# A change to a kernel

A Trainium2 kernel in raw Bass. Each change is traced through the code before it is run; then its result is given, and at the end why.

## The inputs

From the reference program:

~~~python
D_MODEL = 1024
BATCH = 1
SEQ = 256
DEPTH = 2
CTX_LEN = 256
GRID_W = 64
W_FOURIER = D_MODEL // 2
N_FOURIER_GROUPS = 4
W_SSM = D_MODEL // 2
SSM_GROUP = 16
N_SSM_GROUPS = W_SSM // SSM_GROUP
SSM_STATE = 64
DT_MIN = 1e-3
DT_MAX = 1e-1
D_FF = ((8 * D_MODEL // 3 + 255) // 256) * 256
N_EXPERTS = 8
TOP_K = 2
D_FF_EXPERT = 7 * D_MODEL // 2
N_DENSE = (DEPTH + 1) // 2
N_MOE = DEPTH // 2
OFF_SSM = W_FOURIER
OFF_GA = W_FOURIER + W_SSM
OFF_GB = OFF_GA + D_MODEL
IN_COLS = OFF_GB + D_MODEL
EPS = 1e-6
POS_BASE = 10000.0
kernel_name = 'fourier_s5_gated_moe_diffusion_block'
~~~

The reference program's inputs, by name, type and shape:

~~~text
x: float32 [1, 256, 1024]
c: float32 [1, 1024]
ctx: float32 [1, 256, 1024]
c_ctx: float32 [1024]
w_mod: float32 [2, 1024, 6144]
b_mod: float32 [2, 6144]
norm1_g: float32 [2, 1024]
norm2_g: float32 [2, 1024]
w_in: float32 [2, 1024, 3072]
w_four: float32 [2, 512, 1024]
ssm_a_re: float32 [2, 2, 32, 64]
ssm_a_im: float32 [2, 2, 32, 64]
ssm_log_dt: float32 [2, 2, 32]
ssm_b_re: float32 [2, 2, 32, 64, 16]
ssm_b_im: float32 [2, 2, 32, 64, 16]
ssm_c_re: float32 [2, 2, 32, 16, 64]
ssm_c_im: float32 [2, 2, 32, 16, 64]
ssm_d: float32 [2, 512]
w_glu_a: float32 [2, 512, 1024]
w_glu_b: float32 [2, 512, 1024]
w_out: float32 [2, 1024, 1024]
ffn_w_gate: float32 [1, 1024, 2816]
ffn_w_up: float32 [1, 1024, 2816]
ffn_w_down: float32 [1, 2816, 1024]
moe_w_router: float32 [1, 1024, 8]
moe_b_router: float32 [1, 8]
moe_w_gate: float32 [1, 8, 1024, 3584]
moe_w_up: float32 [1, 8, 1024, 3584]
moe_w_down: float32 [1, 8, 3584, 1024]
final_g: float32 [1024]
~~~

## The kernel

This version passes the check below. Parts that the changes do not touch are left out, as marked.

~~~python
from contextlib import ExitStack
import numpy as np
import concourse.bass as bass
from concourse import mybir
F32 = mybir.dt.float32
F32R = mybir.dt.float32r
I32 = mybir.dt.int32
U32 = mybir.dt.uint32
ALU = mybir.AluOpType
ACT = mybir.ActivationFunctionType
AX = mybir.AxisListType
P = 128
D = 1024
KD = D // P
CTX = 256
SEQ = 256
NT = CTX + SEQ
DEPTH = 2
WF = 512
MB = WF // P
CHUNK = 8
NCH = NT // CHUNK
ST = 64
SG = 16
FF = 2816
FB = FF // P
PARTS = (12, 10)
NE = 8
FE = 3584
FCH = FE // 512
EPS = 1e-6
RING = 3
MRING = 3
SLOT = 4096
PLACES = KD // 2 * (SEQ // 64 + 64)
NLAG = 2 * CHUNK - 1
GW = NLAG * SG
ADA_TILES = 12 * DEPTH
MOD_BATCH = (4, 8, 12, ADA_TILES)
FFN_MOD = 12
MOD_TILE = (0, 1, 2, 3, 4, 5, 7, 10, 11, 12, 13, 14)
MOD_BEHIND = (1, 2, 3, 4, 5, 6, 7, 10, 12, 13, 14, 15)
PAIR_TILE = (2, 4, 6, 11, 13, 15)
ROWS_TILE = (4, 11, 15)
ITS = 2 * MB
NBP = 5
# ... lines 47 to 61 stand in the diff
    a = 2 * np.pi * np.outer(p, p) / P
    s = 1.0 / np.sqrt(float(SEQ * P))
    c[:, C_CS:C_CS + P] = np.cos(a) * s
    c[:, C_CS + P:C_CS + 2 * P] = np.sin(a) * s
    t = np.arange(SEQ)
    b = 2 * np.pi * (np.outer(t, t) % SEQ) / SEQ
    c[:, C_CN:C_CN + 512] = np.cos(b).reshape(2, P, SEQ).transpose(1, 0, 2).reshape(P, 512)
    c[:, C_SN:C_SN + 512] = -np.sin(b).reshape(2, P, SEQ).transpose(1, 0, 2).reshape(P, 512)
    for j in range(2):
        c[:, C_MC + j] = p // ST == j
    c[:, C_SEL:C_SEL + 8] = (p[:, None] % 32) == np.arange(8)[None, :]
    return c
def positions():
    t = np.arange(SEQ)
    q = D // 4
    omega = (1.0 / (np.float32(10000.0) ** (np.arange(q, dtype=np.float32) / np.float32(q)))).astype(np.float32)
    ar = (t // 64).astype(np.float32)[:, None] * omega
    ac = (t % 64).astype(np.float32)[:, None] * omega
    e = np.concatenate([np.sin(ar), np.cos(ar), np.sin(ac), np.cos(ac)], axis=-1).astype(np.float32)
    e = e.T.reshape(KD, P, SEQ).transpose(1, 0, 2)
    rows, cols = e[:, 0:KD // 2, ::64].reshape(P, -1), e[:, KD // 2:KD, 0:64].reshape(P, -1)
    return np.concatenate([rows, cols], axis=1)
def program(nc, a, out, bps, cks, gds, uds, yds):
    top = ExitStack()
    with top:
        def sem(name):
            return top.enter_context(nc.semaphore(name))
        def sb(stack, name, shape, dt=F32):
            return stack.enter_context(nc.sbuf_tensor(name, shape, dt))
        ps = top.enter_context(nc.psum_tensor("ps", [P, 8, 512], F32))
        con = sb(top, "con", [P, C_N])
        hT = sb(top, "hT", [P, KD, NT])
        modv = sb(top, "modv", [P, DEPTH, 48, 2])
        bmod = sb(top, "bmod", [P, DEPTH, 48])
        gains = sb(top, "gains", [P, 5, KD])
        nsc = sb(top, "nsc", [P, 4, KD, 2])
        rms = sb(top, "rms", [P, NT])
        epst = sb(top, "epst", [P, 1])
        pick = sb(top, "pick", [P, 15])
        L8 = sb(top, "L8", [P, 3, 32])
        wrt = sb(top, "wrt", [P, KD, NE])
        brt = sb(top, "brt", [P, NE])
        dskip = sb(top, "dskip", [P, DEPTH, MB])
        mrow = sb(top, "mrow", [P, 512])
# ... lines 106 to 112 stand in the diff
        inputs_in = sem("inputs_in")
        placed = sem("placed")
        table_in = sem("table_in")
        raw_in = sem("raw_in")
        ahead_in = [sem(f"ahead_in{i}") for i in range(2)]
        params_in = sem("params_in")
        landed = [sem(f"landed{i}") for i in range(RING)]
        dve_step = sem("dve_step")
        act_step = sem("act_step")
        silu_c_ready = sem("silu_c_ready")
        mod_bank_zero = sem("mod_bank_zero")
        mod_rows_done = sem("mod_rows_done")
        mod_step = sem("mod_step")
        mod_rows_taken = sem("mod_rows_taken")
        mod_cols_done = sem("mod_cols_done")
        mod_cols_taken = sem("mod_cols_taken")
        bbar_ready = sem("bbar_ready")
        powers_made = sem("powers_made")
        bw_stored = [sem(f"bw_stored{i}") for i in range(2)]
        c_made = sem("c_made")
        b_masked = sem("b_masked")
        cw_stored = [sem(f"cw_stored{i}") for i in range(6)]
        lags_done = sem("lags_done")
        g_made = sem("g_made")
        g_stored = sem("g_stored")
        u_stored = sem("u_stored")
        pack_in = sem("pack_in")
        toep_in = sem("toep_in")
        y_stored = [sem(f"y_stored{i}") for i in range(2)]
        ys_in = sem("ys_in")
        sq_ready = sem("sq_ready")
        root_ready = sem("root_ready")
        inv_ready = sem("inv_ready")
        a_block = sem("a_block")
# ... lines 147 to 290 left out
            same = [j for j in range(i) if slot_at[j] == slot]
            slot_at.append(slot)
            use_at.append(len(same) + 1)
            before_at.append(same[-1] if same else None)
        last_use = {}
        for l in range(DEPTH):
            last_use.update({("w_in", l, 1): ("u", l, 3), ("w_in", l, 0): ("f", l, 3),
                             ("w_in", l, 2): ("ga", l, 3), ("w_in", l, 3): ("ga", l, 7),
                             ("w_in", l, 4): ("gb", l, 3), ("w_in", l, 5): ("gb", l, 7),
                             ("w_four", l, 0): ("ya", l, 7), ("w_glu_b", l, 0): ("glub", l, 7),
                             ("w_glu_a", l, 0): ("glua", l, 7), ("w_out", l, 0): ("out", l, 3),
                             ("w_out", l, 1): ("out", l, 7)})
            last_use.update({("bp", l, h): ("E", l, 2 * h + 1, 1) for h in range(2)})
            last_use.update({("ck", l, mh): ("Y", l, mh, 1) for mh in range(2)})
            for n in range(FB // 2):
                last_use[("ffn_gu", l, n)] = ("up", l, 2 * n + 1)
            for n in range(4):
                for part in range(2):
                    last_use[("ffn_down" + str(part), l, n)] = ("down" + str(part), l, 2 * n + 1)
        moe_order = [("gate", 0), ("up", 0)]
        for c in range(1, FCH):
            moe_order += [("gate", c), ("up", c), ("down", c - 1)]
        moe_order += [("down", FCH - 1)]
        moe_at = {k: i for i, k in enumerate(moe_order)}
        def tile_src(key):
            n, l, i = key
            if n == "mod":
                return a["w_mod"][i]
            if n in ("w_in", "w_out"):
                return a[n][l, i]
            if n in ("w_four", "w_glu_a", "w_glu_b"):
                return a[n][l]
            if n[:3] == "ffn":
                return a[n][i]
# ... lines 325 to 330 stand in the diff
        lows.close()
# ... lines 332 to 338 stand in the diff
        zt = sb(mix, "zt", [P, CHUNK, 2, 32])
        lam1 = sb(mix, "lam1", [P, 2, 2 * 32])
        wv = sb(mix, "wv", [P, 2, 2 * 32])
        raw = sb(mix, "raw", [P, 2, 2, 32, SG])
        tmp = sb(mix, "tmp", [P, 32 * SG])
        masks = ExitStack()
        LBs = [sb(masks, f"LB{i}", [P, 4, 2, 32]) for i in range(ITS)]
        masks.close()
        later = ExitStack()
        aT2 = sb(later, "aT2", [P, KD, SEQ])
        later.close()
        mixed = ExitStack()
        Gh = sb(mixed, "Gh", [P, KD, SEQ], F32R)
        mixed.close()
        BP0 = sb(mix, "BP0", [P, 2, 4, P])
        BWs = sb(mix, "BWs", [P, 4, 2, P])
        mixed_low = ExitStack()
        Gl = sb(mixed_low, "Gl", [P, KD, NT], F32R)
        mixed_low.close()
        G = sb(mix, "G", [P, KD, NT])
        pack_lows = ExitStack()
        packl = sb(pack_lows, "packl", [P, MB, NT], F32R)
        pack_lows.close()
        pack = sb(mix, "pack", [P, MB, NT])
        out_high = ExitStack()
        OHs = sb(out_high, "OHs", [P, 2, SLOT], F32R)
        out_high.close()
        out0_high = ExitStack()
        sb(out0_high, "below", [P, 2048])
        OW = sb(out0_high, "OW", [P, 2, SLOT], F32R)
        out0_high.close()
        blocks_first = ExitStack()
        GA0 = sb(blocks_first, "GA0", [P, D], F32R)
        sb(blocks_first, "left0", [P, SLOT - D])
        GAs = [sb(blocks_first, f"GA{i + 1}", [P, D], F32R) for i in range(4)]
# ... lines 374 to 376 left out
        GH0 = sb(blocks_second, "GH0", [P, D], F32R)
        sb(blocks_second, "left2", [P, 512])
        GH2 = sb(blocks_second, "GH2", [P, D], F32R)
        GH1 = sb(blocks_second, "GH1", [P, D], F32R)
        blocks_second.close()
        blocks_four = ExitStack()
        sb(blocks_four, "left5", [P, SLOT])
        FHs = [sb(blocks_four, f"FH{i}", [P, 512], F32R) for i in range(8)]
        blocks_four.close()
        GR = sb(mix, "GR", [P, 2 * SLOT])
        G2 = GR[:, 0:SLOT].rearrange("p (k t) -> p k t", k=KD)
        R3 = GR[:, SLOT:2 * SLOT]
        Q = R3.rearrange("p (a m c) -> p a m c", a=4, m=4)
        par = ExitStack()
        zi = sb(par, "zi", [P, 2, 2 * 32])
        ldt = sb(par, "ldt", [P, 2 * 32])
        zs = sb(par, "zs", [P, 14, 2 * 32])
        zint = sb(par, "zint", [P, 2 * 32], I32)
        par.close()
        four_lows = ExitStack()
        uFl = sb(four_lows, "uFl", [P, MB, NT], F32R)
        four_lows.close()
        uF = sb(mix, "uF", [P, MB, NT])
        prep = ExitStack()
        BPh = [sb(prep, f"BPh{i}", [P, 2, 4, P]) for i in range(NBP - 1)]
        prep.close()
        turns = ExitStack()
        BW1 = sb(turns, "BW1", [P, 4, 2, P])
        turns.close()
        reads = ExitStack()
        sb(reads, "under", [P, 1024])
        CWh = [sb(reads, f"CWh{i}", [P, 2, 4, (CHUNK + 1) * SG]) for i in range(2)]
        reads.close()
        out_high2 = ExitStack()
# ... lines 411 to 417 stand in the diff
        GH4 = sb(blocks_third, "GH4", [P, D], F32R)
        sb(blocks_third, "left4", [P, cw_ - D])
        GH5 = sb(blocks_third, "GH5", [P, D], F32R)
        blocks_third.close()
        BLOCKS = [("ga", 0, m) for m in range(2, 8)] + [("f", 0, m) for m in range(4)] + [("gb", 0, m) for m in range(8)]
        BLOCK_HIGH = [GA0] + [GAs[i % 4] for i in range(9)] + [GH0, GH1, GH2, GH1, GH4, GH5, GH4, GH5]
        GATES = BLOCKS.index(("gb", 0, 0))
        work = ExitStack()
        CWs = [sb(work, f"CW{i}", [P, 2, 4, (CHUNK + 1) * SG]) for i in range(2)]
        CWs += [GR[:, SLOT - i * cw_:SLOT - i * cw_ + cw_].rearrange("p (r g c) -> p r g c", r=2, g=4) for i in (1, 2)]
        CWs += CWh
        Gs = sb(work, "Gs", [P, 2, GW])
# ... lines 430 to 435 stand in the diff
        BPa = [aT[:, 2 * i:2 * i + 2, :].rearrange("p k (h g c) -> p (k h g c)", h=1, g=4)
               .rearrange("p (r g c) -> p r g c", r=2, g=4) for i in range(4)]
        def powers_buffer(l, n):
            if l == 0:
                return BPs[n % NBP][:]
            return BPa[n - 2] if 2 <= n < 6 else BP0[:]
        GLU_HIGH = ([FHs[4 + m][:] for m in range(4)] + [FHs[m][:] for m in range(4)]
                    + [aTh0[:, m, :] for m in range(4)] + [FHs[m][:] for m in range(4)])
        GLU_TILE = ("w_glu_b", "w_glu_a")
        FOUR_HIGH = [aTh0[:, 4 + m, :] for m in range(4)] + [FHs[m][:] for m in range(4)]
        def block_weights(i):
            name, _, m = BLOCKS[i]
            key = ("w_in", 0, {"ga": 2 + m // 4, "f": 0, "gb": 4 + m // 4}[name])
            return key, slice(P * (m % 4), P * (m % 4) + P)
        pack4 = pack[:].rearrange("p m (g c) -> p m g c", g=8)
        sg = sb(mid, "sg", [P, 2, NT])
        ffn_whole = ExitStack()
        hid = sb(ffn_whole, "hid", [P, max(PARTS), NT])
        ffn_whole.close()
        squares = ExitStack()
        SQ = sb(squares, "SQ", [P, KD, NT])
        squares.close()
        ffn = ExitStack()
        hidl = sb(ffn, "hidl", [P, max(PARTS), NT], F32R)
        acc = sb(ffn, "acc", [P, 2, 2, 512])
        sb(ffn, "gap", [P, 256])
        FWH1 = sb(ffn, "FWH1", [P, SLOT], F32R)
        aTh = sb(ffn, "aTh", [P, KD, NT], F32R)
        hidh0 = sb(ffn, "hidh0", [P, 8, NT], F32R)
        FWH = [sb(ffn, "FWH0", [P, SLOT], F32R), FWH1]
        hidh1 = sb(ffn, "hidh1", [P, max(PARTS) - 8, NT], F32R)
        ffn.close()
        mid.close()
        early.close()
        moe = ExitStack()
        XGh = sb(moe, "XGh", [P, KD, 2 * P], F32R)
        XGl = sb(moe, "XGl", [P, KD, 2 * P], F32R)
        hTh = sb(moe, "hTh", [P, 2, 4, P], F32R)
        hTl = sb(moe, "hTl", [P, 2, 4, P], F32R)
        mring = [sb(moe, f"mring{i}", [P, SLOT]) for i in range(MRING)]
        WH = [sb(moe, f"WH{i}", [P, SLOT], F32R) for i in range(2)]
# ... lines 477 to 482 stand in the diff
        mif = sb(moe, "mif", [P, 2, 8])
        wt = sb(moe, "wt", [P, 2, 4])
        oh = sb(moe, "oh", [P, 2, 2, NE])
        sel = sb(moe, "sel", [P, 2, NE])
        comb = sb(moe, "comb", [P, 2, NE + 2])
# ... lines 488 to 501 stand in the diff
        tail.close()
        mlanded = [sem(f"mlanded{i}") for i in range(MRING)]
        down_done = sem("down_done")
        logits_done = sem("logits_done")
        weights_exp = sem("weights_exp")
        top_ready = sem("top_ready")
        sel_ready = sem("sel_ready")
        rank_done = sem("rank_done")
        rank_ready = sem("rank_ready")
        count_ready = sem("count_ready")
        ftok_done = sem("ftok_done")
        ftok_high = sem("ftok_high")
        ftok_low = sem("ftok_low")
        onehot_ready = sem("onehot_ready")
        wtok_ready = sem("wtok_ready")
        last_done = sem("last_done")
        last_added = sem("last_added")
        last_squared = sem("last_squared")
        last_sums = sem("last_sums")
        last_inverse = sem("last_inverse")
        last_spread = sem("last_spread")
        misc_done = sem("misc_done")
        misc_taken = [sem(f"misc_taken{i}") for i in range(2)]
        misc_high = sem("misc_high")
        tile_done = sem("tile_done")
        high_done = sem("high_done")
        low_done = sem("low_done")
        gate_taken = sem("gate_taken")
        hid_ready = sem("hid_ready")
        ye_ready = sem("ye_ready")
        ye_low = sem("ye_low")
        first_half = sem("first_half")
        block = top.enter_context(nc.Block())
        shared = [("S", j) for j in range(4)] + [("T", c) for c in range(5)] + [("W", 0), ("T", 5)]
# ... lines 536 to 543 left out
        for i_ in range(NE // 2):
            first_pass += [(i_,) + m_ for m_ in misc_order
                           if (i_, m_[0], m_[1]) != (0, 0, "S") and not ((i_, m_[0]) == (NE // 2 - 1, 1) and m_[1] in "WG")]
# ... lines 547 to 572 left out
        def _(sp):
            sp.dma_start(silu_c[:], a["cT"]).then_inc(cond_in, 16)
            sp.dma_start(con[:, 0:C_FIRST], a["con"][:, 0:C_FIRST]).then_inc(con_in, 16)
            def ring_load(key):
# ... lines 577 to 580 left out
                if n == RING:
# ... lines 582 to 584 left out
                    sp.dma_start(con[:, C_FIRST:C_N], a["con"][:, C_FIRST:C_N]).then_inc(inputs_in, 16)
# ... lines 586 to 663 left out
            most = sp.value_load(cnti[0:1, 0:1], min_val=0, max_val=SEQ)
# ... lines 665 to 671 left out
            for q in range(4):
                sp.wait_ge(out_ready, 2 * q + 2)
                sp.dma_start(out[:, 2 * q:2 * q + 2, :], fin[:, 2 * q:2 * q + 2, :]).then_inc(out_stored, 16)
            sp.wait_ge(out_stored, 16 * 4)
        @block.scalar
        def _(act):
# ... lines 678 to 688 left out
            for i in range(4):
                last = nc.scalar.activation(silu4[:, :, i, 2 * i:2 * i + 2], silu_c[:], ACT.Silu)
# ... lines 691 to 701 left out
            def masked(l, n):
# ... lines 703 to 711 left out
                for c in range(2):
                    nc.scalar.activation(LBs[n][:].rearrange("p g r (c h) -> p c r g h", c=2)[:, c],
                                         raw[:, 0, :, c0:c0 + 4, :], ACT.Copy,
                                         scale=con[:, C_MC + c:C_MC + c + 1]).then_inc(b_masked, 1)
            def turned(l, n):
# ... lines 717 to 721 left out
                for r in range(2):
                    bank, free = arrived(act, ("turn", l, n, r))
                    dst = GR[:, SLOT * mh + D * q:SLOT * mh + D * q + D] if l == 0 else BW[:].rearrange("p g r c -> p (g r c)")
                    nc.scalar.activation(dst.rearrange("p (g r c) -> p r g c", g=4, r=2)[:, r],
                                         bank.rearrange("p (g c) -> p g c", g=4), ACT.Copy).then_inc(free, 1)
                if l == 1:
                    for r in range(2):
                        taken(act, ("turn", l, n, r))
                    act.dma_start(bps[mh][:, D * q:D * q + D], BW[:].rearrange("p g r c -> p (g r c)"))\
                        .then_inc(bw_stored[b], 16)
            def store_reads(l, n):
# ... lines 733 to 735 left out
                act.dma_start(cks[2 * l + n // 4][:, D * (n % 4):D * (n % 4) + D].rearrange("p (a c) -> p a c", a=8),
# ... lines 737 to 767 left out
            def root(k, l, n):
                bank, free = arrived(act, (k, l, n))
                rows = slice(ST if (l, n) == (1, 1) else 0, P)
                nc.scalar.activation(rms[rows, 0:P], bank[rows, 0:P], ACT.Sqrt, scale=1.0 / D,
# ... lines 772 to 1030 left out
            def take_weights(pas, i, par, to):
                b, _, u = misc_use(pas, i, ("W", 0), par)
                act.wait_ge(misc_done, u + 1)
                nc.scalar.activation(wslot[:, to:to + 1], ps[:, 6 + b, SEQ:SEQ + 1], ACT.Copy)
                nc.scalar.activation(SelT[:, to, :], ps[:, 6 + b, 0:SEQ], ACT.Copy).then_inc(misc_taken[b], 1)
# ... lines 1036 to 1043 left out
            def outputs_high(h, par):
                nc.scalar.activation(yeh[:, 512 * h:512 * h + 512], ps[:, 4 + h, :], ACT.Copy,
# ... lines 1046 to 1085 left out
            most = act.value_load(cnti[0:1, 0:1], min_val=0, max_val=SEQ)
# ... lines 1087 to 1096 left out
            for m in range(KD):
                act.wait_ge(last_added, m + 1)
                nc.scalar.activation(fin[:, m, :], hT[:, m, CTX:NT], ACT.Square).then_inc(last_squared, 1)
            act.wait_ge(last_sums, 1)
            nc.scalar.activation(rms[0:ST, 0:P], ps[0:ST, 4, 0:P], ACT.Sqrt, scale=1.0 / D,
                                 bias=epst[0:ST, 0:1]).then_inc(root_ready, 1)
        @block.vector
        def _(dve):
# ... lines 1105 to 1145 left out
            V.tensor_tensor(h4[:, 0:half], h4[:, 0:half], aT[:, 0, 0:4 * half].rearrange("p (m r) -> p m r", r=4)
                            .unsqueeze(3).to_broadcast([P, half, 4, 64]), ALU.add)
            link(V.tensor_tensor(h4[:, half:KD], h4[:, half:KD], aT[:, 0, 4 * half:PLACES].rearrange("p (m c) -> p m c", c=64)
                                 .unsqueeze(2).to_broadcast([P, half, 4, 64]), ALU.add))
# ... lines 1150 to 1200 left out
            def power(k0, k1, by):
                cnt_ = k1 - k0 + 1
                A_r, A_i = zt[:, k0 - 1:k1, 0, :], zt[:, k0 - 1:k1, 1, :]
                b_r = zt[:, by - 1:by, 0, :].to_broadcast([P, cnt_, 32])
                b_i = zt[:, by - 1:by, 1, :].to_broadcast([P, cnt_, 32])
# ... lines 1206 to 1219 left out
            def tables(l):
# ... lines 1221 to 1224 left out
                wr, wi = (wv[:, r, 32 * l:32 * l + 32].unsqueeze(2).to_broadcast([P, 32, SG]) for r in range(2))
# ... lines 1226 to 1233 left out
            def spread(l, n, which, dst, ks):
# ... lines 1235 to 1239 left out
                lam_r, lam_i = (z_[:, :, r, :].rearrange("p k g -> p g k").unsqueeze(3).to_broadcast([P, 4, cnt_, SG])
                                for r in range(2))
                v_r, v_i = (raw[:, which, r, c0:c0 + 4, :].unsqueeze(2).to_broadcast([P, 4, cnt_, SG]) for r in range(2))
# ... lines 1243 to 1293 left out
            def lag_rows(l, mh):
# ... lines 1295 to 1301 left out
                for m in range(2):
                    last = V.scalar_tensor_tensor(Gs[:, m, o:o + SG], con[:, C_E16:C_E16 + SG],
# ... lines 1304 to 1306 left out
            def mod_columns(n_):
                lo, hi = (MOD_BATCH[n_ - 1] if n_ else 0), MOD_BATCH[n_]
                dve.wait_ge(mod_cols_done, hi // 4)
                V.tensor_tensor(modf[:, 4 * lo:4 * hi, :],
                                ps[:, 3, 8 * lo:8 * hi].rearrange("p (a c) -> p a c", c=2),
                                bmodf[:, 4 * lo:4 * hi].unsqueeze(2).to_broadcast([P, 4 * (hi - lo), 2]),
# ... lines 1313 to 1335 left out
            def norm_gain(l, n_):
                o = 32 if n_ else 8
                link(V.tensor_scalar(nsc[:, 2 * l + n_], modv[:, l, o:o + 8, :], 1.0, None, ALU.add))
                link(V.tensor_tensor(nsc[:, 2 * l + n_], nsc[:, 2 * l + n_],
                                     gains[:, 2 * l + n_, :].unsqueeze(2).to_broadcast([P, KD, 2]), ALU.mult))
# ... lines 1341 to 1438 left out
            def chunk_powers():
                for s_ in range(4):
                    x = L8[:] if s_ == 0 else chunk_pow[:, s_ - 1]
                    y = chunk_pow[:, s_]
                    V.tensor_tensor(sc1[:, 0, :], x[:, 0, :], x[:, 0, :], ALU.mult)
                    V.tensor_tensor(sc1[:, 1, :], x[:, 1, :], x[:, 1, :], ALU.mult)
                    link(V.tensor_tensor(sc2[:, 0, :], x[:, 0, :], x[:, 1, :], ALU.mult))
                    V.tensor_tensor(y[:, 0, :], sc1[:, 0, :], sc1[:, 1, :], ALU.subtract)
                    V.tensor_scalar(y[:, 1, :], sc2[:, 0, :], 2.0, None, ALU.mult)
                    link(V.tensor_scalar(y[:, 2, :], sc2[:, 0, :], -2.0, None, ALU.mult))
            def context_state():
                for s_ in range(5):
# ... lines 1451 to 1457 left out
                    V.tensor_tensor(t1, first, x[:, 0:1, :].unsqueeze(1).to_broadcast([P, n, 2, 32]), ALU.mult)
                    link(V.tensor_tensor(t2[:, :, ::-1, :], first, x[:, 1:3, :].unsqueeze(1).to_broadcast([P, n, 2, 32]), ALU.mult))
# ... lines 1460 to 1462 left out
            for l in range(DEPTH):
# ... lines 1464 to 1506 left out
                l8r = L8[:, 0:1, :].to_broadcast([P, 2, 32])
# ... lines 1508 to 1510 left out
                def scan(lo, hi):
                    with dve.Fori(lo, hi) as i:
                        for u in range(UN):
# ... lines 1514 to 1517 left out
                            V.tensor_tensor(sc1[:], now, l8r, ALU.mult).then_inc(scan_step, 1)
                            V.tensor_tensor(sc2[:, ::-1, :], now, l8x, ALU.mult).then_inc(scan_step, 1)
                            dve.wait_ge(scan_step, sb0 + i * (4 * UN) + 4 * u + 1)
                            V.tensor_tensor(sc1[:], sc1[:], nxt, ALU.add).then_inc(scan_step, 1)
                            dve.wait_ge(scan_step, sb0 + i * (4 * UN) + 4 * u + 3)
                            V.tensor_tensor(nxt, sc1[:], sc2[:], ALU.add).then_inc(scan_step, 1)
# ... lines 1524 to 1652 left out
            iota = con[:, C_IOTA:C_IOTA + 256]
# ... lines 1654 to 1656 left out
            V.tensor_tensor(sel[:], oh[:, :, 0, :], oh[:, :, 1, :], ALU.add).then_inc(sel_ready, 1)
            dve.wait_ge(sel_ready, 1)
            V.tensor_tensor(wt[:, :, 0:1], mx[:, :, 1:2], mx[:, :, 0:1], ALU.subtract).then_inc(top_ready, 1)
            link(V.tensor_scalar(rank[:, :, 0:NE], sel[:], -4096.0, 4096.0, ALU.mult, ALU.add))
# ... lines 1661 to 1667 left out
            dve.wait_ge(rank_done, 1)
            link(V.tensor_tensor(rank[:, :, 0:NE], rank[:, :, 0:NE], ps[:, 7, 16:32].rearrange("p (a e) -> p a e", a=2), ALU.add))
            link(V.reduce_max(cnt[:], ps[:, 7, 32:40], AX.X))
            def onehot(pas, e):
                slots = iota[:, P * pas:P * pas + P]
                for u in range(2):
                    for t in range(2):
                        last = V.tensor_scalar(S[:, t, P * u:P * u + P], slots, rank[:, t, bass.ds(e + u, 1)], None, ALU.is_equal)
# ... lines 1676 to 1707 left out
            def scatter(pas, i, j, par=0):
                b, _, u = misc_use(pas, i, ("S", j), par)
# ... lines 1710 to 1725 left out
            def outputs_low(h, par):
                V.scalar_tensor_tensor(yel[:, 512 * h:512 * h + 512], ps[:, 4 + h, :], wslot[:, par:par + 1],
                                       yeh[:, 512 * h:512 * h + 512].bitcast(F32),
# ... lines 1729 to 1776 left out
            most = dve.value_load(cnti[0:1, 0:1], min_val=0, max_val=SEQ)
# ... lines 1778 to 1794 left out
            for m in range(KD):
                V.scalar_tensor_tensor(fin[:, m, :], hT[:, m, CTX:NT], gains[:, 4, m:m + 1], ps[:, 5, 0:SEQ],
                                       ALU.mult, ALU.mult).then_inc(out_ready, 1)
        @block.tensor
        def _(pe):
# ... lines 1800 to 1824 left out
            def mod_turn(t):
# ... lines 1826 to 1831 left out
                for q in range(4):
                    last = mm(cols[:, q], mrow[:, P * q:P * q + P],
                              con[:, C_SEL:C_SEL + 8].rearrange("p (t c) -> p t c", c=2), start=True, stop=True)
                last.then_inc(mod_cols_done, 1)
            def turn(l, n):
                b = powers_buffer(l, n)
                pe.wait_ge(powers_made, ITS * l + n + 1)
                for r in range(2):
                    bank = bank_for(pe, ("turn", l, n, r))
                    for g in range(4):
                        last = nc.tensor.transpose(bank[:, P * g:P * g + P], b[:, r, g, :], ident)
# ... lines 1843 to 1900 left out
            def split_four(m):
                bank = bank_for(pe, ("ya", 0, m))
                wh = FOUR_HIGH[m].rearrange("p (k c) -> p k c", k=MB)
                wl = ringl[slot_at[stream_at[("w_four", 0, 0)]]][:].rearrange("p (k c) -> p k c", k=MB)
                pe.wait_ge(four_w_high, m + 1)
                for k in range(MB):
                    mm(bank, wh[:, k, :], aTh0[:, k, :], start=(k == 0), stop=False)
                for k in range(MB):
                    pe.wait_ge(four_rest, k + 1)
                    mm(bank, wh[:, k, :], uFl[:, k, :], start=False, stop=False)
                pe.wait_ge(four_w_low, m + 1)
                for k in range(MB):
                    last = mm(bank, wl[:, k, P * m:P * m + P], aTh0[:, k, :], start=False, stop=(k == MB - 1))
                last.then_inc(dense_done, 1)
            def split_glu(i):
                m = i % 8
                bank = bank_for(pe, (("glub", "glua")[i // 8], 0, m))
                wh = GLU_HIGH[i].rearrange("p (k c) -> p k c", k=MB)
                wl = ringl[slot_at[stream_at[(GLU_TILE[i // 8], 0, 0)]]][:].rearrange("p (k c) -> p k c", k=MB)
                pe.wait_ge(glu_w_high, i + 1)
                for k in range(MB):
                    pe.wait_ge(glu_high, k + 1)
                    mm(bank, wh[:, k, :], aTh0[:, 4 + k, :], start=(k == 0), stop=False)
                for k in range(MB):
                    pe.wait_ge(glu_rest, k + 1)
                    mm(bank, wh[:, k, :], packl[:, k, :], start=False, stop=False)
                pe.wait_ge(glu_w_low, i + 1)
                for k in range(MB):
                    last = mm(bank, wl[:, k, P * m:P * m + P], aTh0[:, 4 + k, :], start=False, stop=(k == MB - 1))
                last.then_inc(dense_done, 1)
            def sums(l, n):
                g0 = 2 if (l, n) == (1, 1) else 0
                bank = bank_for(pe, ("ss", l, n))
                for k in range(KD):
# ... lines 1935 to 1941 stand in the diff
                g0 = 2 if (l, n) == (1, 1) else 0
                rows = slice(32 * g0, P)
                bank = bank_for(pe, ("inv", l, n))
                pe.wait_ge(inv_ready, 2 * l + n + 1)
                for g in range(g0, 4):
                    last = mm(bank[:, P * g:P * g + P], ident[rows, 32 * g:32 * g + 1].to_broadcast([P - 32 * g0, P]),
                              rms[rows, 0:P], start=True, stop=True)
                last.then_inc(dense_done, 1)
            def keep_on(bank, n):
                for _ in range(n):
                    mm(bank[:, 0:256], ident, con[:, 0:256], start=True, stop=True)
            for t in range(2):
                mod_sums(t)
            pe.wait_ge(con_in, 16)
            sums(0, 0)
            mod_sums(2)
            idle_bank = bank_for(pe, ("u", 0, 0))
            keep_on(idle_bank, 8)
            mod_sums(3)
            keep_on(idle_bank, 1)
            mod_turn(3)
            inverse_rows(0, 0)
            keep_on(idle_bank, 5)
            def split_outputs():
                banks = [bank_for(pe, ("out", 1, m)) for m in range(8)]
                highs = [v.rearrange("p (k c) -> p k c", k=KD) for v in (OH0[:], OHs[:, 1, :])]
                lows_ = [ringl[slot_at[stream_at[out_tiles[h]]]][:].rearrange("p (k c) -> p k c", k=KD) for h in range(2)]
                for h in range(2):
                    pe.wait_ge(w_high, len(split_tiles) + h + 1)
                    for k in range(KD):
                        pe.wait_ge(mixed_high, KD + k + 1)
                        for m in range(4):
                            mm(banks[4 * h + m][:, 0:SEQ], highs[h][:, k, P * m:P * m + P], Gh[:, k, :],
                               start=(k == 0), stop=False)
                for h in range(2):
                    pe.wait_ge(w_low, len(split_tiles) + h + 1)
                    for m in range(4):
                        for k in range(KD):
                            mm(banks[4 * h + m][:, 0:SEQ], lows_[h][:, k, P * m:P * m + P], Gh[:, k, :],
                               start=False, stop=False)
                        for k in range(KD):
                            pe.wait_ge(mixed_rest, KD + k + 1)
                            last = mm(banks[4 * h + m][:, 0:SEQ], highs[h][:, k, P * m:P * m + P], Gl[:, k, CTX:NT],
                                      start=False, stop=(k == KD - 1))
                        last.then_inc(dense_done, 1)
            def split_mixed():
                for h in range(2):
                    wh = OW[:, 1 - h, :].rearrange("p (k c) -> p k c", k=KD)
# ... lines 1990 to 2079 left out
            for l in range(DEPTH):
# ... lines 2081 to 2111 left out
                def first_transform():
                    pe.wait_ge(inputs_in, 4 * 16)
                    for m in range(4):
                        taken(pe, ("f", l, m))
                        for t in range(2 * l, 4):
                            product(("dft1", l, m, t), [(uF[:, m, P * t:P * t + P], con[:, C_CS:C_CS + 256])], 256)
                def second_transform():
                    for m in range(4):
                        for s in range(l, 2):
                            pairs = []
                            for k in range(2):
                                t = 2 * s + k
                                taken(pe, ("dft1", l, m, t))
                                pairs += [(Q[:, t, m, 0:P], con[:, C_CN + 256 * k:C_CN + 256 * k + 256]),
                                          (Q[:, t, m, P:2 * P], con[:, C_SN + 256 * k:C_SN + 256 * k + 256])]
# ... lines 2127 to 2268 left out
                            first_hidden()
                        elif part is None:
                            wh, wl = (v.rearrange("p (u k c) -> p u k c", u=2, k=KD) for v in (FWH[i_ % 2][:], low))
                            for m in range(2):
                                for u, n_u in enumerate(("gate", "up")):
                                    split_product((n_u, l, 2 * t + m), wh[:, u, :, P * m:P * m + P],
                                                  wl[:, u, :, P * m:P * m + P], lambda k: aTh[:, k, :], aTl, KD, None, i_ + 1)
                                if m == 0 and i_ in PAIR_TILE:
                                    mod_pair(FFN_MOD + 2 * PAIR_TILE.index(i_) + 1)
                        else:
                            wh, wl = (v.rearrange("p (k c) -> p k c", k=PARTS[part])
                                      for v in (FWH[i_ % 2][:, 0:w_], low))
                            for m in range(2):
                                split_product((name[4:], l, 2 * t + m), wh[:, :, P * m:P * m + P],
                                              wl[:, :, P * m:P * m + P], hidh, hidl, PARTS[part],
                                              part * PARTS[0] if t + m == 0 else None, i_ + 1)
                                if m == 0 and i_ in PAIR_TILE:
                                    mod_pair(FFN_MOD + 2 * PAIR_TILE.index(i_) + 1)
                        if i_ - 1 in ROWS_TILE:
                            mod_turn(FFN_MOD + 4 * ROWS_TILE.index(i_ - 1) + 3)
            for k in range(KD):
                pe.wait_ge(a_ready, (2 * DEPTH - 1) * KD + k + 1)
                for t in range(2):
                    last = mm(ps[:, 7 - t, 0:NE], aT[:, k, CTX + P * t:CTX + P * t + P], wrt[:, k, :],
                              start=(k == 0), stop=(k == KD - 1))
                if k == KD - 1:
                    last.then_inc(logits_done, 1)
                for t in range(2):
                    last = nc.tensor.transpose(ps[:, FTOK_BANK[2 * t + k // 4], P * (k % 4):P * (k % 4) + P],
                                               aT[:, k, CTX + P * t:CTX + P * t + P], ident)
                    if k % 4 == 3:
                        last.then_inc(ftok_done, 1)
            keep_on(idle_bank, 5)
# ... lines 2302 to 2311 stand in the diff
                b, n, _ = misc_use(pas, i, what, par)
                if not (pas == 0 and i == "before" and what in (("G", 0), ("G", 1))):
                    pe.wait_ge(misc_taken[b], n)
                return ps[:, 6 + b, :]
            def gather(pas, i, g, par=0):
                bank = misc(pas, i, ("G", g), par)
                for k in range(2):
                    o = P * (2 * g + k)
                    for n, (f, t) in enumerate(((ftokh, 0), (ftokl, 0), (ftokh, 1), (ftokl, 1))):
                        last = mm(bank[:, 2 * P * k:2 * P * k + 2 * P], f[:, t, o:o + P], S[:, t, :],
                                  start=(n == 0), stop=(n == 3))
                last.then_inc(misc_done, 1)
            def turn_weights(pas, i, par, of):
                bank = misc(pas, i, ("W", 0), par)
                for t in range(2):
                    nc.tensor.transpose(bank[:, P * t:P * t + P], S[:, t, P * of:P * of + P].bitcast(F32), ident)
                for t in range(2):
                    last = mm(bank[:, SEQ:SEQ + 1], S[:, t, P * of:P * of + P].bitcast(F32), wtok[:, t, of:of + 1],
                              start=(t == 0), stop=(t == 1))
                last.then_inc(misc_done, 1)
            def turn_hidden(pas, i, x, c, par):
                bank = misc(pas, i, ("T", c), par)
                pe.wait_ge(hid_ready, x * FCH + c + 1)
                for j in range(4):
                    last = nc.tensor.transpose(bank[:, P * j:P * j + P], hd[:, c % 2, P * j:P * j + P], ident)
                last.then_inc(misc_done, 1)
            def scatter(pas, i, j, par, of):
                bank = misc(pas, i, ("S", j), par)
                for i_ in range(2):
                    m = 2 * j + i_
                    for y, part in enumerate((yeh, yel)):
                        last = mm(bank[:, 256 * i_:256 * i_ + 256], part[:, P * m:P * m + P], SelT[:, of, :],
                                  start=(y == 0), stop=(y == 1))
                last.then_inc(misc_done, 1)
# ... lines 2346 to 2367 left out
            def pair(pas, i):
                for par in range(2):
# ... lines 2370 to 2372 left out
                    for t, (kind, c) in enumerate(moe_order):
                        buf = (par + t) % 2
                        high = x * (2 * TILES) + 2 * t
                        if kind == "down":
                            outs = [(ps[:, 4 + h, :],
                                     [((hTh[:, c % 2, j, :], hTl[:, c % 2, j, :]), D * j + 512 * h)
# ... lines 2379 to 2419 left out
                                        scatter(pas, i, j, par, 1 - par)
                            else:
                                turn_hidden(pas, i, x, c - 1, par)
                        if (kind, c) == ("up", 0) and not head:
                            for j in range(2, 4):
                                scatter(pas, i, j, par, 1 - par)
                        if (kind, c) == ("up", 5) and not at_end(pas, i, par):
                            if par:
                                pe.wait_ge(wtok_ready, i + (NE // 2 * pas + 2))
                            turn_weights(pas, i, par, 1 - par)
                        if (kind, c) == ("up", 6):
                            if par and not at_end(pas, i, par):
                                for g in range(2):
                                    gather(pas, i, g, par)
                if not at_end(pas, i, 1):
                    gathered(pas, i, 1)
            begin(0)
            pe.wait_ge(count_ready, 1)
            most = pe.value_load(cnti[0:1, 0:1], min_val=0, max_val=SEQ)
            gathered(0, "before", 0)
            pairs_of(pe, 0, lambda i: pair(0, i))
            with pe.If(most > P):
                begin(1)
                gathered(1, "before", 0)
                pairs_of(pe, 1, lambda i: pair(1, i))
                pe.wait_ge(ye_low, 4 * NE)
            for j in range(4):
                pe.wait_ge(ye_low, 2 * NE - 1 + j // 2)
                for i_ in range(2):
                    m = 2 * j + i_
                    for y, part in enumerate((yeh, yel)):
                        last = mm(ps[:, j, 256 * i_:256 * i_ + 256], part[:, P * m:P * m + P], SelT[:, 1, :],
                                  start=(y == 0), stop=(y == 1))
                last.then_inc(last_done, 1)
# ... lines 2454 to 2460 stand in the diff
            for g in range(2):
                last = mm(ps[:, 5, P * g:P * g + P], ident[0:ST, 32 * g:32 * g + 1].to_broadcast([ST, P]),
                          rms[0:ST, 0:P], start=True, stop=True)
            last.then_inc(last_spread, 1)
def layout(x, c, ctx, c_ctx, w_mod, b_mod, norm1_g, norm2_g, w_in, w_four, ssm_a_re, ssm_a_im, ssm_log_dt,
           ssm_b_re, ssm_b_im, ssm_c_re, ssm_c_im, ssm_d, w_glu_a, w_glu_b, w_out, ffn_w_gate, ffn_w_up,
           ffn_w_down, moe_w_router, moe_b_router, moe_w_gate, moe_w_up, moe_w_down, final_g):
    def cut(w, rows, cols):
        lead = w.shape[:-2]
        k, n = w.shape[-2:]
        w = w.reshape(*lead, k // P, P, n // cols, cols)
        nl = len(lead)
        w = w.transpose(*range(nl), nl + 2, nl + 1, nl, nl + 3)
        return w.reshape(*lead, n // cols, P, (k // P) * cols)
    def vec(v):
        v = v.reshape(*v.shape[:-1], v.shape[-1] // P, P)
        return np.moveaxis(v, -1, 0)
    r = {"con": constants(), "pos": positions()}
    tok = np.concatenate([ctx[0], x[0]], axis=0)
    r["xT"] = tok.T.reshape(KD, P, NT).transpose(1, 0, 2)
    r["cT"] = np.stack([vec(c_ctx), vec(c[0])], axis=-1)
    r["w_mod"] = cut(w_mod, D, 512).reshape(ADA_TILES, P, SLOT)
    r["bmod"] = vec(b_mod)
    r["gains"] = vec(np.stack([norm1_g[0], norm2_g[0], norm1_g[1], norm2_g[1], final_g]))
    r["w_in"] = cut(w_in, D, 512)
    r["w_out"] = cut(w_out, D, 512)
    for n, w in (("w_four", w_four), ("w_glu_a", w_glu_a), ("w_glu_b", w_glu_b)):
        r[n] = cut(w, WF, D)[:, 0]
    def states(v):
        v = v.reshape(DEPTH, 2, MB, 4, 2, ST, -1).transpose(4, 5, 0, 2, 1, 3, 6)
        return v.reshape(P, DEPTH, 32, -1)
    def both(re, im):
        return np.stack([states(re), states(im)], axis=2)
    r["lam"] = np.stack([states(ssm_a_re), states(ssm_a_im)], axis=1).reshape(P, 2, 2 * 32)
# ... lines 2495 to 2499 left out
    g = cut(ffn_w_gate[0], D, 256)
    u = cut(ffn_w_up[0], D, 256)
# ... lines 2502 to 2506 left out
    r["moe_gate"] = cut(moe_w_gate[0], D, 512).reshape(NE * FCH, P, SLOT)
    r["moe_up"] = cut(moe_w_up[0], D, 512).reshape(NE * FCH, P, SLOT)
    r["moe_down"] = moe_w_down[0].reshape(NE, FCH, 4, P, D).transpose(0, 1, 3, 2, 4).reshape(NE * FCH, P, SLOT)
    return {k: np.ascontiguousarray(v) for k, v in r.items()}
def declare(nc, arrays):
    a = {k: nc.dram_tensor("in_" + k, v.shape, F32, kind="ExternalInput").ap() for k, v in arrays.items()}
    out = nc.dram_tensor("out", (P, KD, SEQ), F32, kind="ExternalOutput").ap()
# ... lines 2514 to 2519 left out
def kernel(**inputs):
# ... lines 2521 to 2527 left out
    return np.ascontiguousarray(y.transpose(1, 0, 2).reshape(D, SEQ).T)[None]
~~~

## The check

Each version is built for the chip and then run in the instruction-level simulator with its race detector on. The run must end, and the outputs must be finite and agree with the reference within bounds. A version can fail by a data race, a semaphore race, a deadlock, NaN or inf, wrong values, a read of memory that it has not written, or a refusal by the build. The simulator fills memory that was never written with NaN and refuses most reads of bytes that still belong to an earlier tile.

## Change 1, to the kernel above

~~~diff
--- before.py
+++ after.py
@@ -47,15 +47,15 @@
 READ_BUF = ((3, 2, 0, 1, 3, 2, 0, 1), (4, 5, 0, 1, 4, 5, 0, 1))
 TURNED = ((0, 1, 2, 4, 6), (3, 5, 7))
 HALF_C = NCH // 2
-C_ID, C_ONE, C_SEL, C_E16, C_MC = 0, 128, 256, 264, 280
-C_FIRST = 282
-C_TRI, C_IOTA, C_CS, C_CN, C_SN = 282, 410, 666, 922, 1434
-C_N = 1946
+C_ID, C_ONE, C_SEL, C_E16, C_MC = 0, 128, 160, 168, 184
+C_FIRST = 186
+C_TRI, C_IOTA, C_CS, C_CN, C_SN = 186, 314, 570, 826, 1338
+C_N = 1850
 def constants():
     c = np.zeros((P, C_N), np.float32)
     p = np.arange(P)
     c[:, C_ID:C_ID + P] = np.eye(P)
-    c[:, C_ONE:C_ONE + P] = 1.0
+    c[:, C_ONE:C_ONE + 32] = 1.0
     c[:, C_TRI:C_TRI + P] = p[:, None] < p[None, :]
     c[:, C_E16:C_E16 + SG] = (p[:, None] % SG) == np.arange(SG)[None, :]
     c[:, C_IOTA:C_IOTA + 256] = np.arange(256)
@@ -106,7 +106,7 @@
         modf = modv[:].rearrange("p l a c -> p (l a) c")
         bmodf = bmod[:].rearrange("p l a -> p (l a)")
         ident = con[:, C_ID:C_ID + P]
-        ones = con[:, C_ONE:C_ONE + P]
+        ones = con[:, C_ONE:C_ONE + 32]
         cond_in = sem("cond_in")
         con_in = sem("con_in")
         vectors_in = sem("vectors_in")
@@ -325,6 +325,9 @@
             if n == "bp":
                 return bps[i]
             return cks[l * 2 + i]
+        sc1 = sb(top, "sc1", [P, 2, 32])
+        silu_c = sb(top, "silu_c", [P, KD, 2])
+        sb(top, "to_phase", [P, 32])
         lows = ExitStack()
         aTl = sb(lows, "aTl", [P, KD, NT], F32R)
         ringl = [sb(lows, f"ringl{i}", [P, SLOT], F32R) for i in range(RING)]
@@ -332,7 +335,6 @@
         early = ExitStack()
         aT = sb(early, "aT", [P, KD, NT])
         ring = [sb(early, f"ring{i}", [P, SLOT]) for i in range(RING)]
-        silu_c = sb(early, "silu_c", [P, KD, 2])
         silu4 = sb(early, "silu4", [P, KD, 4, 8])
         mid = ExitStack()
         mix = ExitStack()
@@ -411,7 +413,6 @@
         OH0 = sb(out_high2, "OH0", [P, SLOT], F32R)
         out_high2.close()
         H = sb(mix, "H", [P, NCH + 1, 2, 32])
-        sc1 = sb(mix, "sc1", [P, 2, 32])
         sc2 = sb(mix, "sc2", [P, 2, 32])
         cw_ = 2 * 4 * (CHUNK + 1) * SG
         blocks_third = ExitStack()
@@ -430,6 +431,7 @@
         work.close()
         stage = sb(mix, "stage", [P, MB, NT])
         sb(mix, "behind", [P, 2 * cw_ + 2 * GW - MB * NT])
+        sb(mix, "to_phase_too", [P, 32])
         aTh0 = sb(mix, "aTh0", [P, KD, NT], F32R)
         mix.close()
         BPs = [BP0] + BPh
@@ -477,6 +479,10 @@
         WL = [sb(moe, f"WL{i}", [P, SLOT], F32R) for i in range(2)]
         ftokh = sb(moe, "ftokh", [P, 2, D], F32R)
         ftokl = sb(moe, "ftokl", [P, 2, D], F32R)
+        S = sb(moe, "S", [P, 2, 2 * P], F32R)
+        SelT = sb(moe, "SelT", [P, 2, SEQ], F32R)
+        yeh = sb(moe, "yeh", [P, D], F32R)
+        yel = sb(moe, "yel", [P, D], F32R)
         lg = sb(moe, "lg", [P, 2, NE])
         mx = sb(moe, "mx", [P, 2, 8])
         mi = sb(moe, "mi", [P, 2, 8], U32)
@@ -488,14 +494,10 @@
         rank = sb(moe, "rank", [P, 2, NE + 2])
         cnt = sb(moe, "cnt", [P, 1])
         cnti = sb(moe, "cnti", [P, 1], I32)
-        S = sb(moe, "S", [P, 2, 2 * P], F32R)
         wtok = sb(moe, "wtok", [P, 2, 2])
-        SelT = sb(moe, "SelT", [P, 2, SEQ], F32R)
         wslot = sb(moe, "wslot", [P, 2])
         gs = sb(moe, "gs", [P, 2, 512])
         hd = sb(moe, "hd", [P, 2, 512])
-        yeh = sb(moe, "yeh", [P, D], F32R)
-        yel = sb(moe, "yel", [P, D], F32R)
         moe.close()
         tail = ExitStack()
         fin = sb(tail, "fin", [P, KD, SEQ])[:]
@@ -1935,7 +1937,7 @@
                     pe.wait_ge(sq_ready, KD * (2 * l + n) + k + 1)
                     for g in range(g0, 4):
                         x = SQ if (l, n) == (0, 1) else aT
-                        last = mm(bank[32 * g:32 * g + 32, 0:P], ones[:, 0:32], x[:, k, P * g:P * g + P],
+                        last = mm(bank[32 * g:32 * g + 32, 0:P], ones, x[:, k, P * g:P * g + P],
                                   start=(k == 0), stop=(k == KD - 1))
                 last.then_inc(dense_done, 1)
             def inverse_rows(l, n):
@@ -2302,10 +2304,10 @@
             pe.wait_ge(sel_ready, 1)
             tri = con[:, C_TRI:C_TRI + P]
             mm(ps[:, 7, 16:24], tri, sel[:, 0, :], start=True, stop=True)
-            mm(ps[:, 7, 24:32], ones, sel[:, 0, :], start=True, stop=False)
+            mm(ps[:, 7, 24:32], ones[:, 0:1].to_broadcast([P, P]), sel[:, 0, :], start=True, stop=False)
             mm(ps[:, 7, 24:32], tri, sel[:, 1, :], start=False, stop=True)
-            mm(ps[:, 7, 32:40], ones, sel[:, 0, :], start=True, stop=False)
-            mm(ps[:, 7, 32:40], ones, sel[:, 1, :], start=False, stop=True).then_inc(rank_done, 1)
+            mm(ps[:, 7, 32:40], ones[:, 0:1].to_broadcast([P, P]), sel[:, 0, :], start=True, stop=False)
+            mm(ps[:, 7, 32:40], ones[:, 0:1].to_broadcast([P, P]), sel[:, 1, :], start=False, stop=True).then_inc(rank_done, 1)
             keep_on(idle_bank, 3)
             pe.wait_ge(ftok_low, 2)
             def misc(pas, i, what, par=0):
@@ -2454,7 +2456,7 @@
             for k in range(KD):
                 pe.wait_ge(last_squared, k + 1)
                 for g in range(2):
-                    last = mm(ps[32 * g:32 * g + 32, 4, 0:P], ones[:, 0:32], fin[:, k, P * g:P * g + P],
+                    last = mm(ps[32 * g:32 * g + 32, 4, 0:P], ones, fin[:, k, P * g:P * g + P],
                               start=(k == 0), stop=(k == KD - 1))
             last.then_inc(last_sums, 1)
             pe.wait_ge(last_inverse, 1)
~~~

### Trace

1. Hunks in order.
- Constants: `C_ONE` block narrows from 128 to 32 columns, so `C_SEL`, `C_E16`, `C_MC`, `C_FIRST`, `C_TRI`, `C_IOTA`, `C_CS`, `C_CN`, `C_SN`, `C_N` drop by 96; the fill becomes 32 wide.
- `ones` becomes a 32-column view.
- `sc1`, `silu_c` and a pad `to_phase` are allocated from `top`, before `lows`.
- `silu_c` leaves `early`.
- `sc1` leaves `mix`.
- `to_phase_too` (32 floats) goes before `aTh0`.
- `S`, `SelT`, `yeh`, `yel` move up in `moe`, ahead of `lg`.
- The old four declarations in `moe` go.
- `sums` uses `ones` whole.
- Rank matmuls take `ones[:, 0:1].to_broadcast([P, P])` as stationary.
- Last sums use `ones` whole.

2. Constant table. ID 0-128, ONE 128-160, SEL 160-168, E16 168-184, MC 184-186, `C_FIRST` 186. Then TRI 186-314, IOTA 314-570, CS 570-826, CN 826-1338, SN 1338-1850, and `C_N` = 1850. No block overlaps another, and the fills go by name. The host table and `con` share `C_N`, so the shapes agree.

3. Addresses in floats. `top` changes by -96 + 64 + 16 + 32 = +16, so `lows` and `early` both start 16 later, and `aTl` still lies over `aT`, `ringl` over `ring`. `early` then loses `silu_c` (16), so `silu4` and the base of `mid` keep their old addresses. Does anything inside `mix` shift onto a neighbour? Taken from the base of `mid`, `H` stays at 21760-25920. `sc2` moves to 25920-25984, `GH4`, `CW0` and `stage` start at 25984 instead of 26048, and `aTh0` becomes 28800-32896, formerly 28832-32928. All of these still lie past the end of `H`. `BPh` and `OH0` end at 25856, below them. `hidh1`, at 25856-27904, meets `sc2` and `stage` as before, with the same row pairs: `stage` row 1 was 26560-27072 and is now 26496-27008, covering `hidh1` rows 1 and 2 both times. The peak falls by 32 floats, so space is not a concern.

4. `moe` is 16 later against `mid`. `WH0` is 1792-5888 in `mid` coordinates and ends exactly at the end of `G` row 0 (5376-5888). `WH1` 5888-9984 ends at `pack` row 0's end. `ftokh` ends at 20224, the end of `uF` row 0. The rows met are the same or fewer. `S`, `SelT`, `yeh`, `yel` now cover 22272-25344, and `lg` starts at 25344, inside the span of `OH0`, as it did before. The printed reads of `OH0` are in `split_outputs`, which precedes `a_ready` and therefore the logits. Some first writers of the small tiles are in left-out lines; nothing printed contradicts the order.

5. `sc1` and `silu_c`. `sp.dma_start(silu_c[:], a["cT"])` writes it and the activation into `silu4` reads it. In `top` neither is aliased, and the scan's waits on `scan_step` are unchanged. Fewer hazards result.

6. Rank matmuls. A step-0 stationary operand of [128, 128] in F32 has a counterpart in `ident[rows, 32 * g:32 * g + 1].to_broadcast(...)`. Partitions come from dim 0 with a one-row step, and the later dim is an element step, which fits the operand rule in the Trainium skill's SBUF page. Column 0 of `ones` is 1.0 on every partition, so the value is that of the old 128-wide block. `sums` takes 32 columns into 32 output partitions, the same shape as before.

7. Which literal column ranges of `con` remain? `keep_on` has one: `mm(bank[:, 0:256], ident, con[:, 0:256], start=True, stop=True)`. Formerly 0-256 was inside `C_FIRST` = 282. Now `C_FIRST` = 186, so columns 186-256 belong to `C_TRI` and arrive with the other transfer. The question is whether PE has waited for that transfer.

8. The writers. SP issues `sp.dma_start(con[:, 0:C_FIRST], ...)` with `con_in`, and later, inside `ring_load` under `if n == RING:`, `sp.dma_start(con[:, C_FIRST:C_N], ...).then_inc(inputs_in, 16)`. So columns 186-1850 signal only `inputs_in`, and are issued at the load with `n` = 3.

9. The PE stream by hand: `mod_sums(0)`, `mod_sums(1)`, `pe.wait_ge(con_in, 16)`, `sums(0, 0)`, `mod_sums(2)`, `idle_bank = bank_for(...)`, `keep_on(idle_bank, 8)`. The first of the eight matmuls reads 70 columns of the second transfer. The only `con` wait so far is `con_in`, which covers 0-186. PE's printed wait `pe.wait_ge(inputs_in, 4 * 16)` is in `first_transform`, inside the layer loop, far later.

10. Could another chain order it? `sums(0, 0)` waits on `sq_ready` per k; its producers' waits are partly left out. The printed position add uses `aT` as table storage and needs nothing from TRI or beyond. `mod_sums(2)` belongs to tile 2, loaded before the `n` = 3 load. Even `mod_sums(3)` comes only after the first `keep_on`, and the DMA page states that completion is not FIFO per issuing engine; only the full semaphore count shows landing. No printed line orders the read behind the write.

11. Nor is the write held behind the read: nothing printed makes SP wait for `keep_on`. So the DMA write of `con[:, 186:256]` and the PE read are unordered on every schedule. If the read comes before the landing, it also meets NaN fill in the idle bank; that depends on timing. The later `keep_on` calls (1 and 5, early) read the same columns; the one near the router follows the `inputs_in` wait and is harmless.

12. Weighing. The layout moves, the broadcast stationary and the smaller table all hold. The `con[:, 0:256]` read crossing the shrunken `C_FIRST` is the fault. The unordered pair exists whatever the timing, so a data race on `con` between SP's second constant transfer and PE's first `keep_on` is the forecast. An unwritten read is the second possibility, should the transfer be later than the matmul. What could save it is an `inputs_in` wait in a left-out line before `sq_ready`.

Verdict before the run: it fails with a data race (chance of passing: 5 in 100).

### Result

The version read memory that it had not written, or went out of bounds.

~~~text
RuntimeError: Attempt to read data for sbuf tensor con (id: 6) accessed memory that's partially uninitialized
~~~

## Trying a fix

Steps 7 to 9 found it: `con` is partly unwritten because `keep_on` reads columns 0:256 while `con_in` covers only 0:186. Bounding both operands by `C_FIRST` mends every call without a new wait; no other printed literal range of `con` has this slip.

~~~diff
--- before.py
+++ after.py
@@ -1952,5 +1952,5 @@
             def keep_on(bank, n):
                 for _ in range(n):
-                    mm(bank[:, 0:256], ident, con[:, 0:256], start=True, stop=True)
+                    mm(bank[:, 0:C_FIRST], ident, con[:, 0:C_FIRST], start=True, stop=True)
             for t in range(2):
                 mod_sums(t)
~~~

After `con_in`, all 186 columns that `keep_on` reads have landed, and the second transfer writes none of them. The destination is narrower than before inside the same idle bank, and no printed line reads those products. Counts and space totals stay as they are. The remaining risk is a second fault behind this one: the moved tiles in `mix` and `moe`, or the broadcast stationary in the rank matmuls. The trace found those sound, so passing is likely. Chance of passing: 89 in 100.

The patched version passed the check.

The run confirms that bounding the read by `C_FIRST` clears the fault; the patched version was not run on a chip. It is a cure, since `keep_on` no longer touches columns of the second transfer, and it adds no wait. It gives up 70 of the 256 columns that each of these matmuls streamed. Another place to mend is the moving operand alone, reading `ident` twice through a broadcast, which would keep all 256.

## Why change 1 failed

A reader may touch only columns whose landing is ordered before the read, for instance by its own wait on the transfer's semaphore or through a chain of other engines' waits. The rule comes from the code (which transfer fills which columns) and the message. Before the change `C_FIRST` was 282, so the literal 256 lay inside the first transfer. The message does not name the reading instruction. The repair shows that the read is the one in `keep_on`; it changes every call alike, so that the first call is the one reported is only likely.

On a chip the unlanded bytes would merely be stale, and these products serve only to keep PE busy: `bank_for(pe, ("u", 0, 0))` is an idle bank whose later use is in left-out lines. No printed line shows the values reaching an output, so harm on a chip is unclear (not run).

The trace in hindsight. Steps 7 to 10 found the cause. The error is in steps 11 and 12, which put the race first and the uninitialized read second, as only possible "should the transfer be later than the matmul". Step 11 also puts the NaN fill "in the idle bank": the unwritten bytes are in `con`, the operand that is read, while the idle bank is only where `keep_on` writes. It was assumed that the pair itself would be reported first. The printed code left the other report open: the second transfer is issued only at `if n == RING:`, while `keep_on(idle_bank, 8)` follows `con_in`, `sums(0, 0)` and `mod_sums(2)`. A read that comes before its bytes land meets the simulator's unwritten memory, and the check as described names such a read separately from a race. The printed lines do not fix the timing. Step 11 also speaks of one `keep_on` near the router; two are printed there, `keep_on(idle_bank, 5)` and `keep_on(idle_bank, 3)`, and both follow the `inputs_in` wait.

Step 11's "unordered on every schedule" went beyond the printed lines, because the producers behind `sq_ready` are partly left out, as steps 10 and 12 themselves allow; the run bore it out in so far as no wait held the read until the bytes had landed. The race is the same defect under another name; the patched version has neither, since its `keep_on` no longer touches those columns.

To carry over. When a table that arrives in two transfers is repacked, check every literal column range against the new boundary and against the waits, direct or through other engines, that order its reader behind the transfer. Where the reader comes before the second transfer lands, an unwritten read may be what is reported, as here, and not a race.
